# A change to a kernel

A Trainium2 kernel in raw Bass. Each change is traced through the code before it is run; then its result is given, and at the end why.

## The inputs

From the reference program:

~~~python
D_MODEL = 1024
BATCH = 1
SEQ = 512
DEPTH = 2
GRID_W = 64
CTX_LEN = 256
N_Q_HEADS = 8
N_KV_HEADS = 2
HEAD_DIM = 64
ATTN_WIDTH = N_Q_HEADS * HEAD_DIM
KV_WIDTH = N_KV_HEADS * HEAD_DIM
Q_BLOCK = 128
ROPE_THETA = 10000.0
POOL_WINDOWS = (2, 4, 8, 16)
N_POOL_GROUPS = 4
POOL_GROUP_DIM = 128
POOL_WIDTH = N_POOL_GROUPS * POOL_GROUP_DIM
MIX_IN_WIDTH = ATTN_WIDTH + 2 * KV_WIDTH + POOL_WIDTH
MIX_OUT_WIDTH = ATTN_WIDTH + POOL_WIDTH
CONV_WIDTH = D_MODEL
CONV_K = 3
N_EXPERTS = 16
EXPERT_FF = 1024
CAPACITY_FACTOR = 2
NORM_EPS = 1e-6
DEEPNORM_ALPHA = (2 * DEPTH) ** 0.25
DEEPNORM_BETA = (8 * DEPTH) ** -0.25
LRU_WIDTH = D_MODEL // 2
LRU_BLOCKS = 8
LRU_BLOCK = LRU_WIDTH // LRU_BLOCKS
CONV_WIDTH_2 = 4
LRU_C = 8.0
RET_HEADS = 8
RET_DIM = 64
RET_WIDTH = RET_HEADS * RET_DIM
RET_CHUNK = 128
RET_THETA = 10000.0
AB_IN = 2 * LRU_WIDTH + 4 * RET_WIDTH
AB_OUT = LRU_WIDTH + RET_WIDTH
NSA_HEADS = 16
NSA_KV_GROUPS = 4
NSA_HEAD_DIM = 64
CMP_LEN = 32
SLC_LEN = 64
def setup_inputs(seed=0):
    out = dict(first_inputs(seed))
    for name, value in second_inputs(seed + 1).items():
        if name != "x":
            out[name + "_2"] = value
    return out
def setup_inputs(seed=0):
    import zlib
    import numpy as np
    out = dict(_drawn_inputs(seed))
    spreads = {}
    factors = {'ctx': 8.0,
     'c_ctx': 3.017,
     'b_mod': 5.708,
     'q_norm_g': 8.0,
     'k_norm_g': 8.0,
     'pool_scale': 8.0,
     'attn_norm_2': 5.291,
     'gate_a_b_2': 8.0,
     'gate_x_b_2': 8.0,
     'cmp_pe_k_2': 64.0,
     'cmp_pe_v_2': 64.0,
     'ffn_norm_2': 5.931,
     'final_norm_2': 32.632}
    for name, (base, spread) in spreads.items():
        noise = np.random.default_rng([zlib.crc32(name.encode()), seed]).standard_normal(out[name].shape)
        drawn = base * np.exp(spread * noise) if base else spread * noise
        out[name] = __import__('jax').numpy.asarray(drawn.astype(out[name].dtype))
    for name, factor in factors.items():
        out[name] = (out[name] * factor).astype(out[name].dtype)
    return out
~~~

## The kernel

This version passes the check below. Parts that the changes do not touch are left out, as marked.

~~~python
from contextlib import ExitStack
from itertools import islice
import numpy as np
import concourse.bass as bass
from concourse import mybir
F32 = mybir.dt.float32
F32R = mybir.dt.float32r
ALU = mybir.AluOpType
ACT = mybir.ActivationFunctionType
AX = mybir.AxisListType.X
P = 128
D = 1024
S = 512
NT = S // P
# ... lines 15 to 17 left out
E = 16
# ... lines 19 to 24 left out
N_CMP = (S - 32) // 16 + 1
HALF = 512
# ... lines 27 to 37 left out
class Lane:
# ... lines 39 to 43 left out
    def wait_ge(self, sem, value):
        if value > self.seen.get(sem.name, 0):
            self.seen[sem.name] = value
            self.eng.wait_ge(sem, value)
# ... lines 48 to 55 left out
        self.k.note(("end", stage, self.name), self.sem, self.n)
# ... lines 57 to 62 left out
        self.holder, self.turn = [None] * 8, {}
    def take(self, T, job, ring=(0, 8), n=1):
        lo, hi = ring
        at = -(-self.turn.get(ring, 0) // n) * n
        self.turn[ring] = at + n
        i = lo + at % (hi - lo)
        for b in range(i, i + n):
            if self.holder[b] is not None:
                freed = self.k.every("free", *self.holder[b])
                assert freed or self.k.counting, self.holder[b]
                for sem, value in freed:
                    T.wait_ge(sem, value)
            self.holder[b] = job
        self.place[job] = (i, n)
        return self.of(job)
    def of(self, job):
        i, n = self.place[job]
        return self.ap[:, i, :] if n == 1 else self.ap[:, i:i + n, :]
class Arena:
    def __init__(self, nc, offset, words):
        self.nc, self.offset, self.words, self.at, self.made = nc, offset, words, 0, 0
    def place(self, at, shape, dtype=F32):
# ... lines 85 to 148 left out
class Units:
    def __init__(self, k, plan):
        self.k, self.plan = k, plan
        self.n0 = k.n_units
# ... lines 153 to 158 left out
        for key, src, _ in self.plan:
# ... lines 160 to 163 left out
        key, src, take = self.plan[i]
# ... lines 165 to 168 left out
    def hi(self, A, i):
        view, hi, lo = self.views(i)
        A.wait_ge(*self.k.at("landed", self.plan[i][0]))
        A.wait_ge(*self.k.at("unit used", self.n0 + i - 2))
        act(A, hi, view, ACT.Copy, ("unit hi", self.n0 + i))
    def lo(self, V, i):
        view, hi, lo = self.views(i)
        key = self.plan[i][0]
        V.wait_ge(*self.k.at("landed", key))
        V.wait_ge(*self.k.at("unit hi", self.n0 + i))
        done = [("weights used", key)] if self.last_of[key] == i else []
        tt(V, lo, view, hi.bitcast(F32), ALU.subtract, ("unit split", self.n0 + i), *done)
    def ready(self, T, i):
        T.wait_ge(*self.k.at("unit split", self.n0 + i))
        return self.views(i)[1:]
def tt(V, out, a, b, op, *names):
    V.wait_ge(*V.last())
    V.eng.tensor_tensor(out, a, b, op).then_inc(*V.mark(*names))
# ... lines 187 to 192 left out
def stt(V, out, a, s, b, op0, op1, *names):
    V.wait_ge(*V.last())
    V.eng.scalar_tensor_tensor(out, a, s, b, op0, op1).then_inc(*V.mark(*names))
# ... lines 196 to 204 left out
def copy(V, out, in_, *names):
    V.wait_ge(*V.last())
    V.eng.tensor_copy(out, in_).then_inc(*V.mark(*names))
def act(A, out, in_, fn, *names, **kw):
    A.wait_ge(*A.last())
    A.eng.activation(out, in_, fn, **kw).then_inc(*A.mark(*names))
# ... lines 211 to 215 left out
def mm(T, out, lhsT, rhs, start, stop, *names):
    ins = T.eng.matmul(out, lhsT, rhs, start=start, stop=stop)
    if names:
        ins.then_inc(*T.mark(*names))
# ... lines 220 to 272 left out
        self.T, self.V, self.A, self.G, self.Y = (
            Lane(self, n, self.sem(f"{n}_done")) for n in ("pe", "dve", "act", "pool", "sync"))
        self.psum = Psum(self, ctx.enter_context(nc.psum_tensor("psum", [P, 8, HALF], F32))[:, :, :])
# ... lines 276 to 305 left out
    def at(self, *name):
        got = self.table.get(name)
        if got is None:
            assert self.counting or name[0] == "unit used" and name[1] < 0, name
            return self.T.sem, 0
        assert len(got) == 1, name
        return got[0]
# ... lines 313 to 318 left out
        if key not in self.load_sems:
# ... lines 320 to 338 left out
def chunk_units(name, w, c0, c1, n0, n1):
    plan = []
    for p0 in range(c0, c1, 8):
        p1 = min(p0 + 8, c1)
# ... lines 343 to 350 left out
def feature_bank(k, T, units, i, j, x, job, last, ring=(0, 8), chunk=None):
    hi, lo = units.ready(T, i)
    s = slice(j * P, (j + 1) * P)
    bank = k.psum.take(T, job, ring)
# ... lines 355 to 361 left out
def feature_pe(k, T, units, x, job, chunk=None):
    at = 0
# ... lines 364 to 368 left out
def token_pe(k, T, units, tiles, job, width, total, ring=(0, 8), between=None):
# ... lines 370 to 372 left out
        hi, lo = units.ready(T, i)
# ... lines 374 to 400 left out
    def act(self, A):
        k, m = self.k, self.mods[0]
        A.wait_ge(*k.at("cond zero"))
        A.wait_ge(*k.at("loaded", "cond"))
        for i in range(2):
            act(A, m["cond"][:, :, i], m["raw"][:, i, :], ACT.Silu, ("cond", i))
class Modulation(Nothing):
# ... lines 408 to 411 left out
        self.key = ("mod", layer)
        self.steps = self.HALVES
    def pool(self, G):
        d, cols = self.k.dram, self.m["bias_cols"]
# ... lines 416 to 421 left out
    def products(self, T, j, ring=None):
# ... lines 423 to 426 left out
        bank = k.psum.take(T, (*self.key, j), ring or self.ring)
# ... lines 428 to 434 left out
    def sums(self, T, i, ring=None):
# ... lines 436 to 438 left out
        bank = k.psum.take(T, (*self.key, "sum", i), ring or self.ring)
# ... lines 440 to 443 left out
    def part_out(self, lane, j, before=None):
# ... lines 445 to 453 left out
    def sum_out(self, V, i):
        k = self.k
        V.wait_ge(*k.at("full", *self.key, "sum", i))
        bank = k.psum.of((*self.key, "sum", i)).rearrange("p (n g r) -> p n r g", n=4, g=4)
        cols = self.m["cols"][:, 4 * i:4 * i + 4, :]
# ... lines 459 to 527 left out
def spread_pe(k, T, key, diag, ring=(0, 7)):
    for half in range(2):
        T.wait_ge(*k.at("diag", key))
        T.wait_ge(*k.at("ones"))
        bank = k.psum.take(T, (key, "spread", half), ring)
# ... lines 533 to 535 left out
class PostNorm(Nothing):
    alone, reader = False, None
    POOLED = NT - 2
    def __init__(self, k, key, gate_cols, gain_name, bias_name, layer):
        self.k, self.key, self.gate_cols, self.layer = k, key, gate_cols, layer
        self.names = gain_name, bias_name
        self.row, self.diag = k.arena(D), k.arena(NC, P)
# ... lines 543 to 559 left out
        job = (self.key, "out", t, half)
# ... lines 561 to 565 left out
    def z_of(self, t, half=None):
        z = self.z[:, t % self.z.shape[1], :]
        return z if half is None else z[:, half * HALF:(half + 1) * HALF]
    def stats(self, V, t):
        k = self.k
        b = t % self.mv.shape[1]
        if t >= self.z.shape[1]:
            V.wait_ge(*k.at("full", self.reader, "turn", t - self.z.shape[1], 1))
            V.wait_ge(*k.at(self.key, "norm", t - self.z.shape[1]))
        for half in range(2):
# ... lines 576 to 581 left out
    def finish(self, V, t):
        b = t % self.mv.shape[1]
        V.wait_ge(*self.k.at(self.key, "root", t))
        recip(V, self.r[:, b, :], self.r[:, b, :])
        stt(V, self.mv[:, b, 1:2], self.mv[:, b, 0:1], -1.0, self.r[:, b, :], ALU.mult, ALU.mult, (self.key, "shift", t))
    def gained(self, V, t):
        k = self.k
        V.wait_ge(*k.at(self.key, "norm", t))
        if t == 0:
            V.wait_ge(*k.at("loaded", f"{self.key}_gain"))
        tt(V, k.h[:, t, :], self.normed(t), self.gain, ALU.mult, (self.key, "gained", t))
        if t >= self.POOLED or self.alone:
            tt(V, k.h[:, t, :], k.h[:, t, :], self.bias, ALU.add, (self.key, "h", t))
    def normed(self, t):
        self.k.V.wait_ge(*self.k.at(self.reader, "h split", t))
# ... lines 597 to 601 left out
    def norm_act(self, A, t):
        b = t % self.mv.shape[1]
        self.root_act(A, t)
        A.wait_ge(*self.k.at(self.key, "shift", t))
        self.normal(A, t, self.r[:, b, :], self.mv[:, b, 1:2])
# ... lines 607 to 609 left out
    def normal(self, A, t, scale, bias):
        act(A, self.k.h[:, t, :], self.z_of(t), ACT.Identity, (self.key, "norm", t), scale=scale, bias=bias)
    def norm_pool(self, G, t):
        k = self.k
        if t < self.POOLED:
            G.wait_ge(*k.at(self.key, "gained", t))
# ... lines 616 to 622 stand in the diff
        self.k, self.key, self.layer = k, key, layer
        self.names = gain_name, bias_name
        self.gain, self.bias, self.z = memory.gain, memory.bias, memory.z
        self.st, self.mv, self.r = memory.st, memory.mv, memory.r
    def combine(self, V, t, half):
        job = (self.key, "out", t, half)
        V.wait_ge(*self.k.at("full", *job))
        return self.k.psum.of(job)
# ... lines 631 to 645 stand in the diff
            job = (self.key, "out", t, half)
            names = [("free", *job)] + ([(self.key, "norm", t)] if half else [])
            act(A, self.z_of(t, half), self.k.psum.of(job), ACT.Identity, *names, scale=scale, bias=bias)
def project_out_sync(k, Y, key, w):
    for half in range(2):
        k.ring.load(Y, (key, half), rows(w, 0, NC, half * HALF, (half + 1) * HALF))
def project_out_tile(k, T, key, xT, t, ring=(0, 7), halves=(0, 1)):
    for half in halves:
        T.wait_ge(*k.at("landed", (key, half)))
        w = k.ring.pieces[(key, half)]
        job = (key, "out", t, half)
        bank = k.psum.take(T, job, ring)
# ... lines 658 to 662 left out
class MixerOut(Nothing):
    def __init__(self, k, key, before, m, w, xT, gain, bias, layer, heads=False, rest=None):
        self.k, self.key, self.before, self.w, self.xT, self.heads = k, key, before, w, xT, heads
        self.norm = PostNorm(k, key, m["cols"][:, 16:24, 0], gain, bias, layer)
        self.next = None
        self.rest = rest
    def sync(self, Y):
# ... lines 670 to 673 left out
        own = self.w[0:HALF].rearrange("(i g d) n -> i d g n", i=2, g=4)
        for half in range(2):
# ... lines 676 to 704 left out
    def act(self, A):
        self.k.fence(A, self.before)
        self.norm.spread(A, 0)
        for t in range(NT - 1):
            self.norm.norm_act(A, t)
            self.next.split_act(A, t)
            for q in range(2):
                self.next.turned_out(A, t, q)
            self.next.part_out(A, t)
        for q in range(2):
            self.next.turned_out(A, NT - 1, q)
        self.norm.root_act(A, NT - 1)
        A.end(self.key)
        self.next.exp_act(A)
        self.norm.normal_act(A, NT - 1)
        self.next.split_act(A, NT - 1)
# ... lines 721 to 752 left out
def rotate(V, x0, x1, out0, out1, cos, sin, tmp, shape, read=(), done=()):
    n, heads, half = shape
# ... lines 755 to 772 left out
class AttnInputs(Nothing):
    KEY = "attn in"
    KV, FILL, TURN, Q = (0, 3), (2, 4), (0, 2), (4, 8)
    NK = (CTX + S) // P
    PAD = 16
    def __init__(self, k, m, first, cat):
        self.k, self.m, self.first = k, m, first
# ... lines 780 to 789 left out
        self.half = k.arena.place(cat + 6 * S, (2, HALF))
        first.parts = self.inv
# ... lines 792 to 870 left out
        for i, (n0, n1) in enumerate(((0, 4), (4, self.NK))):
# ... lines 872 to 890 left out
        for half in range(2):
# ... lines 892 to 913 left out
        for i, (n0, n1) in enumerate(((0, 4), (4, self.NK))):
# ... lines 915 to 929 left out
        at = 0 if what == "k" else 16 + 16 * what[1]
        return self.st[:, at:at + n]
    def root(self, A, what, n):
        s = self.stat(what, n)
        A.wait_ge(*self.k.at("mean square", what))
        act(A, s, s, ACT.Sqrt, ("root", what))
    def dve(self, V):
        k, m, f = self.k, self.m, self.first
        cols = m["cols"]
        for i in range(2):
            self.kv_units.lo(V, i)
        for half in range(2):
# ... lines 942 to 957 left out
        V.wait_ge(*k.at("root", "k"))
# ... lines 959 to 974 left out
        for h in range(2):
            st = self.stat(("q", h), 16)
            V.wait_ge(*k.at("root", ("q", h)))
# ... lines 978 to 994 left out
    def turn(self, V, x, t0, tiles, heads, *names):
# ... lines 996 to 1001 left out
class Attention(Nothing):
# ... lines 1003 to 1009 left out
        k.arena.at = inputs.heads_end
# ... lines 1011 to 1020 left out
    def pool(self, G):
# ... lines 1022 to 1027 left out
        for g in range(4):
# ... lines 1029 to 1035 left out
            means, own = x.dbl[:, (g + 1) % 2, 0:S], x.pad[:, g, PAD:PAD + S]
# ... lines 1037 to 1046 left out
        last = len(self.steps)
# ... lines 1048 to 1066 left out
        for i, bank, at, n0, n1 in ((0, 0, 0, 0, 512), (1, 1, 256, 0, 256), (1, 2, 0, 256, self.N), (0, 1, 0, 512, self.N)):
# ... lines 1068 to 1089 left out
        job = ("pt", n, i, k0)
# ... lines 1091 to 1101 left out
        for job in ((n, 0, 0), (n, 0, 4), (n, 1, 0)):
# ... lines 1103 to 1105 left out
        bank = k.psum.of(("values", g))
# ... lines 1107 to 1115 left out
    def act(self, A):
        k = self.k
        k.fence(A, AttnInputs.KEY)
        act(A, self.sum[:, self.BUFS - 1, 0:1], k.ones[:, 0:1], ACT.Exp)
        last = len(self.steps)
        for n in range(last + 3):
            if 2 <= n < last + 2:
                self.turned(A, n - 2, 0, 0)
            if n < last:
                b = n % self.BUFS
                A.wait_ge(*k.at("max", n))
                if n >= self.BUFS:
                    A.wait_ge(*k.at("full", "pt", n - self.BUFS, 1, 0))
                for i in range(2):
                    act(A, self.prob[:, b, i, :], self.score_view(n)[:, i, :], ACT.Exp,
                        *([("exp", n), ("free", "scores", n)] if i else []),
                        bias=self.neg[:, b, i:i + 1], scale=1.0, accum_out=self.sum[:, b, i:i + 1])
            if self.last_of_group(n - 3):
                g = self.steps[n - 3][0]
                A.wait_ge(*k.at("full", "values", g))
                act(A, self.m["catT"][:, g, :], k.psum.of(("values", g)), ACT.Copy, ("free", "values", g))
            if (g := self.pool_step(n - 1)) is not None:
                A.wait_ge(*k.at("full", "p out", g))
                act(A, self.m["catT"][:, 4 + g, :], k.psum.of(("p out", g)), ACT.Copy, ("free", "p out", g),
                    scale=self.p_scale[:, g:g + 1])
            if 2 <= n < last + 2:
                self.turned(A, n - 2, 1, 0)
            self.filler.step_act(A, n)
        A.end(self.KEY)
# ... lines 1145 to 1147 left out
        last = len(self.steps)
# ... lines 1149 to 1160 left out
    def normalise(self, V, n):
        b = n % self.BUFS
        sm, pr = self.sum[:, b, :], self.prob[:, b]
# ... lines 1164 to 1167 left out
    for wait in ready:
        T.wait_ge(*wait)
    for c in range(NC):
        job = (key, "turn", c)
        bank = k.psum.take(T, job)
        for t in range(NT):
            tr(T, k, bank[:, t * P:(t + 1) * P], src[:, t, c * P:(c + 1) * P], *([("full", *job)] if t == NT - 1 else []))
class ShortConv(Nothing):
    KEY = "conv"
    def __init__(self, k, m, experts):
        self.k, self.m, self.experts, self.before = k, m, experts, experts.end_key
# ... lines 1179 to 1181 left out
        k.arena.at = experts.work_at
# ... lines 1183 to 1186 left out
        self.norm = experts.norm
        self.gain, self.bias, self.scale, self.shift = (k.arena.place(experts.cols_at + 8 * i, (NC,)) for i in range(4))
        w = k.dram["w_conv_in"]
        plans = [column_units(("conv_in", part), w, part * D, (part + 1) * D) for part in (1, 2, 0)]
        self.units = Units(k, [u for three in zip(*plans) for u in three])
        k.arena.at = top
# ... lines 1193 to 1198 left out
    def pe(self, T):
        k = self.k
        banks = []
        for t in range(NT):
            T.wait_ge(*k.at(self.before, "norm", t))
            for c in range(2 * t + 2):
                first = t if c < 2 * t else 0
# ... lines 1206 to 1215 left out
    def act(self, A):
        k = self.k
        A.wait_ge(*k.at("end", self.before, "pe"))
        self.units.hi(A, 0)
        A.wait_ge(*k.at("conv scales"))
        for c in range(0, NC, 2):
            A.wait_ge(*k.at("conv shifted", c))
            act(A, self.uT[0][:, c, :], self.tmp[:, c % 4, :], ACT.Copy, ("conv u hi", c))
            A.wait_ge(*k.at("full", self.KEY, "turn", c + 1))
            if c >= 4:
                A.wait_ge(*k.at("conv u", c - 3))
            act(A, self.tmp[:, (c + 1) % 4, :], k.psum.of((self.KEY, "turn", c + 1)), ACT.Identity,
                ("free", self.KEY, "turn", c + 1), ("conv shifted", c + 1), scale=self.scale[:, c + 1:c + 2], bias=self.shift[:, c + 1:c + 2])
            A.wait_ge(*k.at("conv shifted", c + 1))
            act(A, self.uT[0][:, c + 1, :], self.tmp[:, (c + 1) % 4, :], ACT.Copy, ("conv u hi", c + 1))
        for n in range(len(self.units)):
            if n + 1 < len(self.units):
                self.units.hi(A, n + 1)
            if n % 3 == 2:
                for j in range(2):
                    i = 2 * (n // 3) + j
                    A.wait_ge(*k.at("full", "conv", "c", i))
                    if i >= 2:
                        A.wait_ge(*k.at("free", "conv", "x", i - 2))
                    act(A, self.c_sb[:, j, :], k.psum.of(("conv", "c", i)), ACT.Copy, ("free", "conv", "c", i))
        A.end(self.KEY)
    def scales(self, V):
        k, cols = self.k, self.m["cols"]
# ... lines 1244 to 1251 left out
    def shifted(self, V, c):
        k = self.k
        V.wait_ge(*k.at("full", self.KEY, "turn", c))
# ... lines 1255 to 1280 left out
    def gate(self, V, i):
# ... lines 1282 to 1286 left out
        ts(V, y, z[:, b, 0:S], self.taps[:, 0, i:i + 1], None, ALU.mult, None)
        stt(V, y, z[:, b, 1:S + 1], self.taps[:, 1, i:i + 1], y, ALU.mult, ALU.add)
        stt(V, y, z[:, b, 2:S + 2], self.taps[:, 2, i:i + 1], y, ALU.mult, ALU.add)
# ... lines 1290 to 1296 stand in the diff
    ROUTING = (0, 3)
    def __init__(self, k, layer, m, before, rest=None):
        self.k, self.layer, self.before, self.rest = k, layer, before, rest
        self.key = ("experts", layer)
        self.end_key = f"scatter{layer}"
        cols = m["cols"]
        self.shift, self.scale, self.gate_cols = cols[:, 24:32, 0], cols[:, 32:40, 0], cols[:, 40:48, 0]
        place, at = k.arena.place, k.arena.at
        self.xeT = place(at, (E // 2, NC, P))
        self.high = place(at, (E // 2, NC, P), F32R)
# ... lines 1307 to 1311 left out
        self.aff, self.rank, self.slot_gate, self.mx, self.best = (
            place(small, (NT, E)), place(small + 64, (NT, E)), place(small + 128, (E,)), place(small + 144, (NT,)),
            place(small + 152, (8,)))
# ... lines 1315 to 1319 left out
        self.slotsT = place(parts, (8, S), F32R)
        onehot = parts + 2 * NT * D
# ... lines 1322 to 1324 left out
        self.pick, self.part, self.shifted, self.logits = (
            place(w + 448, (E,)), place(w + 464, (2, P)), place(w + 720, (NT, E)), place(w + 784, (NT, E)))
# ... lines 1327 to 1330 left out
        self.onehot = [place(onehot + g * NT * HALF, (NT, HALF), F32R) for g in range(2)]
# ... lines 1332 to 1340 left out
        self.row = place(work + 4 * D, (D,))
        assert self.cols_at + 4 * NC <= k.arena.words
        self.norm = SumNorm(k, self.end_key, self, "ln_ffn_g", "ln_ffn_b", layer)
        self.after = self.source = None
    def low_of(self, pair):
        return self.low[min(pair // 2, 2)][:, pair % 2 if pair < 4 else pair - 4, :]
    def order(self):
        jobs = [(t, half) for t in range(NT) for half in range(2)]
        for e in range(E):
            yield "up", e
            if e == 1:
                yield "flip", 0
                yield "rows", 1
                yield "gates", (0, 0)
                yield "turned", 1
            if e == 2:
                yield "gates", (0, 1)
            if e in (3, 5):
                yield "rows", (e + 1) // 2
                yield "gates", (0, (e + 1) // 2)
# ... lines 1361 to 1366 stand in the diff
                yield "flip", e
            if e in (7, 8):
                yield from (("slots", t) for t in (2 * e - 14, 2 * e - 13))
            if e == 8:
                yield from (("gates", (1, pr)) for pr in range(4))
            if 9 <= e <= 12:
# ... lines 1373 to 1381 stand in the diff
        T.wait_ge(*k.at(self.before, "sum", t, q))
        job = (key, "turn", t, q)
        bank = k.psum.take(T, job, (0, 7))
# ... lines 1385 to 1402 left out
        k, key = self.k, self.key
        bank = k.psum.take(T, (key, "rows"), (7, 8))
# ... lines 1405 to 1407 left out
        k, key = self.k, self.key
# ... lines 1409 to 1412 left out
    def logits_pe(self, T, t):
        k, key = self.k, self.key
        T.wait_ge(*k.at(key, "router"))
        for q in range(2):
            T.wait_ge(*k.at("free", key, "turn", t, q))
        bank = k.psum.take(T, (key, "part", t), (0, 7))
# ... lines 1419 to 1424 left out
        k, key = self.k, self.key
# ... lines 1426 to 1430 left out
        k, key = self.k, self.key
        T.wait_ge(*k.at(key, "pick"))
        T.wait_ge(*k.at("free", key, "part", t))
        bank = k.psum.take(T, (key, "logits", t), (0, 7))
        mm(T, bank[:, 0:E], self.part[:, t % 2, :], self.pick, True, True, ("full", key, "logits", t))
    def logits_dve(self, V, t):
        k, key = self.k, self.key
# ... lines 1438 to 1441 left out
        k, key = self.k, self.key
        if t >= 2:
            lane.wait_ge(*k.at("full", key, "part", t - 2))
        job = (key, "turn", t, q)
# ... lines 1446 to 1454 left out
    def pool_row(self, G, t):
        k, key = self.k, self.key
        hi = self.h_parts[0][:, t, :]
        G.wait_ge(*k.at(key, "h hi", t))
        G.wait_ge(*G.last())
        G.eng.tensor_tensor(self.h_parts[1][:, t, :], k.h[:, t, :], hi.bitcast(F32), ALU.subtract).then_inc(
# ... lines 1461 to 1498 left out
    def pe(self, T):
        k, key = self.k, self.key
        T.wait_ge(*k.at(key, "aff"))
        bank = k.psum.take(T, (key, "affT"), self.ROUTING)
# ... lines 1503 to 1528 left out
    def act(self, A):
        k, key = self.k, self.key
        A.wait_ge(*k.at("full", self.before, "out", NT - 1, 1))
        for c in range(NC):
            act(A, self.diag[:, c, :], k.ident, ACT.Copy, *([("diag", self.end_key)] if c == NC - 1 else []),
                scale=self.gate_cols[:, c:c + 1])
        if self.rest:
            self.rest.rest_act(A)
        for half in range(2):
            A.wait_ge(*k.at("full", self.end_key, "spread", half))
            act(A, self.row[:, half * HALF:(half + 1) * HALF], k.psum.of((self.end_key, "spread", half)), ACT.Copy,
                ("free", self.end_key, "spread", half))
        self.rows_act(A, 0)
# ... lines 1542 to 1559 stand in the diff
            after.chunks_act(A)
            after.units.hi(A, 1)
        A.end(self.end_key)
    def nothing(self, lane, e):
        pass
    def dve(self, V):
        k, key = self.k, self.key
        mx, aff = self.mx, self.aff
# ... lines 1568 to 1599 left out
        for t in range(NT):
            self.is_slot(V, 0, t, 2, E // 2)
        for t in range(NT):
            self.is_slot(V, 1, t, 0, E // 2)
        for what, e in self.order():
            {"slots": self.slots_dve, "up": self.up_dve, "down": self.down_dve, "gates": self.gates_dve, "rows": self.rows_dve, "turned": self.turned_dve,
             "gather": self.gather_dve, "back": self.back_dve}.get(what, self.nothing)(V, e)
        after = self.after
        self.norm.norms_dve(V, after)
        if after:
# ... lines 1610 to 1617 stand in the diff
        k = self.k
        G.wait_ge(*k.at(self.end_key, "back", 0, NT - 1, 1))
        if self.conv:
            self.conv.load_norm(G)
        G.wait_ge(*k.at(self.end_key, "back", 1, NT - 1, 1))
        self.norm.pool_loads(G)
        if self.after:
            k.loads(G, "norm_gains", k.norm_gains)
# ... lines 1626 to 1631 stand in the diff
           self.k.slot_ids.unsqueeze(1).to_broadcast([P, e1 - e0, CAP]),
           self.rank[:, t, 8 * g + e0:8 * g + e1].unsqueeze(2).to_broadcast([P, e1 - e0, CAP]), ALU.is_equal,
           (self.key, "onehot", g, t, e0))
    def rows_pe(self, T, p):
        k, key = self.k, self.key
        own = slice(p * P, (p + 1) * P)
        for half in range(2):
            job = (key, "rows", p, half)
            bank = k.psum.take(T, job, (0, 8) if p else self.ROUTING)
            for t in range(NT):
                T.wait_ge(*k.at(key, "onehot", 0, t, 2 if p else 0))
                T.wait_ge(*k.at(key, "h hi", t))
                T.wait_ge(*k.at(key, "h split", t))
# ... lines 1645 to 1656 left out
    def rows_out(self, lane, p, half):
        job = (self.key, "rows", p, half)
        lane.wait_ge(*self.k.at("full", *job))
        if p >= 2:
            lane.wait_ge(*self.k.at(self.key, "y split", 2 * p - 3))
# ... lines 1662 to 1687 left out
    def gather_pe(self, T, c):
# ... lines 1689 to 1691 left out
        for t in range(NT):
            T.wait_ge(*k.at(self.key, "onehot", 1, t, 0))
            for i, part in enumerate(self.h_parts):
                end = t == NT - 1 and i == 1
                mm(T, bank, part[:, t, long_chunk(c)], self.onehot[1][:, t, :], t == 0 and i == 0, end,
                   *([("full", *job)] if end else []))
    def gates_pe(self, T, job):
        k, key = self.k, self.key
# ... lines 1700 to 1705 stand in the diff
               t == 0, t == NT - 1, *([("full", key, "gates", *job)] if t == NT - 1 else []))
    def gates_dve(self, V, job):
        k, key = self.k, self.key
# ... lines 1709 to 1715 stand in the diff
            T.wait_ge(*k.at("free", key, "gather", NC - 1))
            job = (key, "slots", t, g)
            bank = k.psum.take(T, job)
            for i in range(4):
                tr(T, k, bank[:, i * P:(i + 1) * P], self.onehot[g][:, t, i * P:(i + 1) * P].bitcast(F32),
# ... lines 1721 to 1731 left out
    def up_pe(self, T, e):
# ... lines 1733 to 1735 left out
        for w in ("w_exp_gate", "w_exp_up"):
            bank = k.psum.take(T, (key, w, e))
            for c in range(NC):
                if w == "w_exp_gate" and c % 4 == 0 and e in (0, 2, 4, 6):
                    T.wait_ge(*k.at("free", key, "pair", e // 2, c // 4))
# ... lines 1741 to 1788 left out
    def y_parts(self, e):
        q, pair = slice(64 * (e % 2), 64 * (e % 2) + 64), e // 2
        hi = self.high[q, pair]
        lo, y = [x.rearrange("p (c n) -> p c n", c=NC) for x in (self.low_of(pair)[q, :], self.y[q, :])]
        return hi, lo, y, self.slot_gate[q, e:e + 1]
    def flip_act(self, A, e):
        k, key = self.k, self.key
        A.wait_ge(*k.at("full", key, "hid", e))
        if e >= 2:
            A.wait_ge(*k.at("full", key, "down", e - 2))
        act(A, self.hidT[:, e % 2], k.psum.of((key, "hid", e)).rearrange("p (a b) -> p a b", a=4), ACT.Copy, ("free", key, "hid", e))
        if e:
# ... lines 1801 to 1813 stand in the diff
        k, key = self.k, self.key
        q = slice(64 * (e % 2), 64 * (e % 2) + 64)
        V.wait_ge(*k.at("full", key, "down", e))
# ... lines 1817 to 1860 stand in the diff
        V.wait_ge(*k.at("full", *name))
        if i == 0:
            stt(V, hv, hv, ALPHA, k.psum.of(name), ALU.mult, ALU.add, ("free", *name), (self.end_key, "back", *job))
        else:
            tt(V, hv, hv, k.psum.of(name), ALU.add, ("free", *name), (self.end_key, "back", *job))
class Normed:
# ... lines 1867 to 1876 left out
    def mean(self, V, t0, t1):
        V.wait_ge(*self.k.at(self.key, "square", t1 - 1))
        inverse_root_a(V, self.r[:, t0:t1], self.r[:, t0:t1], 1.0 / D, (self.key, "mean", t1 - 1))
    def root(self, A, t0, t1):
        A.wait_ge(*self.k.at(self.key, "mean", t1 - 1))
        act(A, self.r[:, t0:t1], self.r[:, t0:t1], ACT.Sqrt, (self.key, "root", t1 - 1))
    def diagonals(self, V, t0, t1):
        k = self.k
        V.wait_ge(*k.at(self.key, "root", t1 - 1))
        recip(V, self.r[:, t0:t1], self.r[:, t0:t1])
        for t in range(t0, t1):
            ts(V, self.diag[:, t, :], k.ident, self.r[:, t:t + 1], None, ALU.mult, None, (self.key, "diag", t))
# ... lines 1889 to 1911 left out
    def hi(self, A, t):
        k = self.k
        A.wait_ge(*k.at("loaded", "norm_gains"))
        for c in range(NC):
            job = (self.key, "turn", t, c // 4)
            A.wait_ge(*k.at("full", *job))
            act(A, self.dst[0][:, c, t * P:(t + 1) * P], k.psum.of(job)[:, c % 4 * P:(c % 4 + 1) * P], ACT.Copy,
                (self.key, "hi", t, c), scale=self.gain[:, c:c + 1])
# ... lines 1920 to 1927 left out
    def lo(self, V, t):
        k = self.k
        V.wait_ge(*k.at("loaded", "norm_gains"))
        for c in range(NC):
            job, s = (self.key, "turn", t, c // 4), slice(t * P, (t + 1) * P)
            V.wait_ge(*k.at(self.key, "hi", t, c // 4 * 4 + 3))
            names = [("free", *job)] if c % 4 == 3 else []
            if t == NT - 1:
                names.append((self.key, "x", c))
            stt(V, self.dst[1][:, c, s], k.psum.of(job)[:, c % 4 * P:(c % 4 + 1) * P], self.gain[:, c:c + 1],
                self.dst[0][:, c, s].bitcast(F32), ALU.mult, ALU.subtract, *names)
# ... lines 1939 to 1945 left out
    def chunks_act(self, A):
        k = self.k
        A.wait_ge(*k.at("loaded", "norm_gains"))
        for c in range(NC):
            A.wait_ge(*k.at("full", self.key, "turn", c))
# ... lines 1951 to 2008 left out
    def act(self, A):
        self.k.fence(A, self.before)
        self.after.units.hi(A, 0)
        for t in range(NT):
            self.after.tile_act(A, t)
        A.end(self.key)
    def pool(self, G):
        G.end(self.key)
class SplitOut(ResidualOut):
# ... lines 2018 to 2047 left out
    def tile(self, T, t, half):
# ... lines 2049 to 2051 left out
        T.wait_ge(*k.at(self.key, "x split", t))
        for c in range(NC):
            T.wait_ge(*k.at(self.key, "weights split", 4 * half + c // 2))
# ... lines 2055 to 2091 left out
    def act(self, A):
        self.k.fence(A, self.before)
        self.input_hi(A, 1)
        for i in range(4):
            self.weights_hi(A, i)
        self.input_hi(A, 2)
        self.input_hi(A, 3)
        for i in range(4, 8):
            self.weights_hi(A, i)
        self.input_hi(A, 0)
        self.after.units.hi(A, 0)
        for t in range(NT):
            self.after.tile_act(A, t)
        A.end(self.key)
class Swiglu(Nothing):
    GROUP = 12
    def __init__(self, k, layer, before, ring):
# ... lines 2109 to 2117 left out
        for f0 in range(0, NF, self.GROUP):
# ... lines 2119 to 2121 left out
            down = [Units(k, chunk_units(("w2", layer, half), w2, f0, f1, half * HALF, (half + 1) * HALF)) for half in range(2)]
# ... lines 2123 to 2150 left out
    def act(self, A):
        self.k.fence(A, self.before)
        todo = islice(self.all_units(), 2, None)
        before = None
        for f0, f1, up, down in self.groups:
            for n in range(len(up)):
                if f0 or n:
                    self.next_hi(A, todo)
                if n % 2:
                    for b in range(2):
                        self.gate_act(A, f0, n, b, before)
            for half in range(2):
                for i in range(len(down[half])):
                    self.next_hi(A, todo)
            before = (self.key, "out", f0, 1, NT - 1)
        self.after.tail_act(A)
        A.end(self.key)
# ... lines 2168 to 2175 left out
    def gate_act(self, A, f0, n, b, before):
        k = self.k
        gate = self.up_job(f0, n - 1, b)
        j = f0 + n // 2 * 2 + b
        A.wait_ge(*k.at("full", *gate))
# ... lines 2181 to 2213 left out
    def gate_dve(self, V, f0, n, b, before):
        k = self.k
        gate, up = self.up_job(f0, n - 1, b), self.up_job(f0, n, b)
        j = f0 + n // 2 * 2 + b
        V.wait_ge(*k.at("free", *gate))
# ... lines 2219 to 2236 left out
class Recurrent(Nothing):
# ... lines 2238 to 2240 left out
    FILL, O, TURNED = (0, 2), (2, 3), (3, 4)
# ... lines 2242 to 2369 left out
    def project_pe(self, T, part, t, half):
        k = self.k
        T.wait_ge(*k.at("landed", (self.KEY, half)))
        T.wait_ge(*k.at(self.KEY, "weights split", part, half))
        high, low = self.weights(part, half)
# ... lines 2375 to 2377 left out
        for c in range(4):
            i = 4 * part + c
            T.wait_ge(*k.at(self.KEY, "x split", i))
# ... lines 2381 to 2391 left out
    def weights_hi(self, A, part, half):
# ... lines 2393 to 2395 left out
        A.wait_ge(*k.at("unit used", u.n0 + part))
        act(A, self.weights(part, half)[0], k.ring.pieces[(self.KEY, half)][:, 4 * part:4 * part + 4, :], ACT.Copy,
            (self.KEY, "weights hi", part, half))
    def weights_lo(self, V, part, half):
        k = self.k
        high, low = self.weights(part, half)
# ... lines 2402 to 2459 left out
    def act(self, A):
# ... lines 2461 to 2512 left out
        for p in range(4):
# ... lines 2514 to 2517 left out
            A.wait_ge(*k.at("ret mean square", p))
# ... lines 2519 to 2537 left out
    def dve(self, V):
# ... lines 2539 to 2541 left out
        for phase in range(-2, 12):
# ... lines 2543 to 2568 left out
            if phase == 6:
                for j in range(4):
                    r, i, u = self.r[:, j, :], self.i[:, j, :], self.u[:, j, :]
                    V.wait_ge(*k.at("lru root", j))
# ... lines 2573 to 2664 left out
    def scaled(self, V, p):
# ... lines 2666 to 2670 left out
        V.wait_ge(*k.at("ret root", p))
# ... lines 2672 to 2681 left out
class SparseInputs(Nothing):
    KEY = "nsa in"
    BUFS = 8
    def __init__(self, k, before):
# ... lines 2686 to 2711 left out
        first = dict(q0=0, q1=512, s=1536, w=2048, g=2560)
# ... lines 2713 to 2740 left out
    def pe(self, T):
# ... lines 2742 to 2758 left out
        T.wait_ge(*k.at("nsa gates"))
# ... lines 2760 to 2917 left out
    def compress_dve(self, V, i):
        k = self.k
        places = [(slice(32 * j, 32 * j + N_CMP), self.vc[:, j, :]) for j in range(4)] if i else [(slice(0, N_CMP), self.cmp_tm)]
        for p in range(2):
            V.wait_ge(*k.at("full", "cmp down", i, p))
# ... lines 2923 to 2930 left out
class SparseAttention(Nothing):
# ... lines 2932 to 2954 left out
    def first(self, n):
# ... lines 2956 to 3008 left out
    def transposes(self, T, n):
# ... lines 3010 to 3012 left out
        pr = self.prob_view(n)
# ... lines 3014 to 3078 left out
    def act(self, A):
        k = self.k
        k.fence(A, SparseInputs.KEY)
        last = len(self.units)
        for n in range(last + 4):
            if n >= 4 and self.last(n - 4):
                self.values_out(A, *self.units[n - 4][:2])
            if n < last:
                self.exps(A, n)
            if 2 <= n < last + 2:
                self.turned(A, n - 2, 0)
                if self.late(n - 2):
                    self.turned(A, n - 2, 1)
        A.end(self.KEY)
# ... lines 3093 to 3095 left out
    def exps(self, A, n):
# ... lines 3097 to 3099 left out
        pr, sc = self.prob_view(n), self.scores_view(n)
# ... lines 3101 to 3129 left out
    def maxima(self, V, n):
# ... lines 3131 to 3135 left out
        if branch == 0:
# ... lines 3137 to 3143 left out
            pr = self.prob_view(n)[:, :, 0:N_CMP]
# ... lines 3145 to 3151 left out
    def normalise(self, V, n):
# ... lines 3153 to 3155 left out
        pr = self.prob_view(n)
        gates = self.x.gates[:, t, :].rearrange("p (a g r b) -> p b g a r", a=2, g=2, b=3)[:, branch]
        V.wait_ge(*k.at("nsa exp", n))
        if branch == 0:
            sm = self.sum[:, b, :]
            pr = pr[:, :, 0:N_CMP]
# ... lines 3162 to 3175 left out
class Final(Nothing):
# ... lines 3177 to 3184 left out
    def tail_act(self, A):
        for t in range(NT):
            A.wait_ge(*self.k.at(self.before, "h", t))
            act(A, self.scaled[:, t, :], self.k.h[:, t, :], ACT.Square, ("final square", t), accum_out=self.r[:, t:t + 1])
            A.wait_ge(*self.k.at("final mean", t))
            act(A, self.r[:, t:t + 1], self.r[:, t:t + 1], ACT.Sqrt, ("final root", t))
    def tail_dve(self, V, add):
# ... lines 3192 to 3194 left out
        for t in range(NT):
# ... lines 3196 to 3200 left out
            V.wait_ge(*k.at("final root", t))
# ... lines 3202 to 3209 left out
def plan(k, out):
# ... lines 3211 to 3222 left out
    first = FirstModulation(k, 0, m0, AttnInputs.FILL)
# ... lines 3224 to 3258 left out
    q_at, n0 = last + 2 * NC * S, second_ffn.norm.units.n0
# ... lines 3260 to 3304 left out
def kernel(**inputs):
# ... lines 3306 to 3328 left out
    for name, v in a.items():
        v = np.ascontiguousarray(v)
        arrays[f"in_{name}"] = v
        dram[name] = nc.dram_tensor(f"in_{name}", v.shape, F32, kind="ExternalInput").ap()
# ... lines 3333 to 3336 left out
~~~

## The check

Each version is built for the chip and then run in the instruction-level simulator with its race detector on. The run must end, and the outputs must be finite and agree with the reference within bounds. A version can fail by a data race, a semaphore race, a deadlock, NaN or inf, wrong values, a read of memory that it has not written, or a refusal by the build. The simulator fills memory that was never written with NaN and refuses most reads of bytes that still belong to an earlier tile.

## Change 1, to the kernel above

~~~diff
--- before.py
+++ after.py
@@ -616,7 +616,6 @@
             G.wait_ge(*G.last())
             G.eng.tensor_tensor(k.h[:, t, :], k.h[:, t, :], self.bias, ALU.add).then_inc(*G.mark((self.key, "h", t)))
 class SumNorm(PostNorm):
-    POOLED = NT - 1
     def normed(self, t):
         return self.z_of(t)
     def __init__(self, k, key, memory, gain_name, bias_name, layer):
@@ -631,15 +630,14 @@
     def norms_dve(self, V, after=None):
         for t in range(NT):
             self.stats(V, t)
+            if after and t == NT - 1:
+                after.mean(V, 0, 1)
+                after.diagonals(V, 0, 1)
+            elif after and t:
+                self.gained(V, t - 1)
             self.finish(V, t)
-            if not after:
-                continue
-            if t == NT - 1:
-                after.mean(V, 0, 1)
-            if t:
-                self.gained(V, t - 1)
         if after:
-            after.diagonals(V, 0, 1)
+            self.gained(V, NT - 2)
             self.gained(V, NT - 1)
     def normal(self, A, t, scale, bias):
         for half in range(2):
@@ -1290,7 +1288,7 @@
         V.wait_ge(*k.at("full", "conv", "b", i))
         tt(V, y, y, k.psum.of(("conv", "b", i)), ALU.mult, ("free", "conv", "b", i))
 class Experts(Nothing):
-    PARTS = ((0, 4), (4, 6), (6, 8))
+    PARTS = ((0, 4), (4, 6))
     AHEAD = 6
     BESIDE = (3, 4, 4, 5, 6, 6, 7, 7)
     conv = None
@@ -1361,6 +1359,8 @@
             yield from (("gather", c) for c in range(NC) if self.BESIDE[c] == e)
             if e in (3, 5):
                 yield "turned", (e + 1) // 2
+            if e == E - 1:
+                yield from (("plus", j) for j in jobs[:2])
             if e:
                 yield "down", e - 1
             if e:
@@ -1373,9 +1373,9 @@
                 yield from (("back", (0, *j)) for j in jobs[2 * (e - 9):2 * (e - 8)])
             if e in (13, 14):
                 yield from (("back", (1, *j)) for j in jobs[4 * (e - 13):4 * (e - 12)])
-        yield from (("plus", j) for j in jobs[:2])
+        yield from (("plus", j) for j in jobs[2:4])
         yield "down", E - 1
-        yield from (("plus", j) for j in jobs[2:self.AHEAD])
+        yield from (("plus", j) for j in jobs[4:self.AHEAD])
         yield from (("back", (2, *j)) for j in jobs)
     def turn_pe(self, T, t, q):
         k, key = self.k, self.key
@@ -1542,18 +1542,18 @@
         self.turned_act(A, 0)
         for what, e in self.order():
             {"slots": self.slots_act, "up": self.up_act, "flip": self.flip_act, "rows": self.rows_act, "turned": self.turned_act}.get(what, self.nothing)(A, e)
-        self.down_act(A, E - 1)
         after = self.after
         for t in range(NT):
-            if after and t == NT - 1:
+            self.norm.norm_act(A, t)
+            if after and t == 0:
+                after.units.hi(A, 0)
+            if after and t == NT - 2:
                 A.wait_ge(*k.at("end", self.end_key, "pe"))
                 after.square(A, 0)
-            self.norm.norm_act(A, t)
+                after.root(A, 0, 1)
         if after:
-            after.root(A, 0, 1)
             after.square(A, 1)
             after.square(A, 2)
-            after.units.hi(A, 0)
             after.root(A, 1, 3)
             after.square(A, 3)
             after.root(A, 3, 4)
@@ -1610,8 +1610,8 @@
             for t0, t1 in ((1, 3), (3, 4)):
                 after.mean(V, t0, t1)
                 after.diagonals(V, t0, t1)
-            after.units.lo(V, 0)
             after.chunks_dve(V)
+            V.wait_ge(*k.at("unit split", after.units.n0))
             after.units.lo(V, 1)
         V.end(self.end_key)
     def pool(self, G):
@@ -1626,6 +1626,7 @@
             G.wait_ge(*k.at("loaded", f"{self.end_key}_gain"))
             for t in range(NT):
                 self.norm.norm_pool(G, t)
+            self.after.units.lo(G, 0)
         G.end(self.end_key)
     def is_slot(self, V, g, t, e0, e1):
         tt(V, self.onehot[g][:, t, e0 * CAP:e1 * CAP].rearrange("p (e j) -> p e j", j=CAP),
@@ -1700,6 +1701,15 @@
         g, pr = job
         bank = k.psum.take(T, (key, "gates", *job))
         pair = 4 * g + pr
+        if pair == E // 2 - 1:
+            for e in range(2):
+                for half in range(2):
+                    for t in range(NT):
+                        end = t == NT - 1
+                        mm(T, bank[64 * half:64 * half + 64, 2 * e:2 * e + 2],
+                           self.onehot[g][:, t, pr * P + 64 * e:pr * P + 64 * e + 64].bitcast(F32), self.aff[:, t, 2 * pair:2 * pair + 2],
+                           t == 0, end, *([("full", key, "gates", *job)] if end and e and half else []))
+            return
         for t in range(NT):
             T.wait_ge(*k.at(key, "onehot", g, t, 0 if g or pr == 0 else 2))
             mm(T, bank[:, 0:2], self.onehot[g][:, t, pr * P:(pr + 1) * P].bitcast(F32), self.aff[:, t, 2 * pair:2 * pair + 2],
@@ -1709,7 +1719,8 @@
         g, pr = job
         pair = 4 * g + pr
         V.wait_ge(*k.at("full", key, "gates", *job))
-        copy(V, self.slot_gate[:, 2 * pair:2 * pair + 2], k.psum.of((key, "gates", *job))[:, 0:2], ("free", key, "gates", *job))
+        own = slice(0, 4, 3) if pair == E // 2 - 1 else slice(0, 2)
+        copy(V, self.slot_gate[:, 2 * pair:2 * pair + 2], k.psum.of((key, "gates", *job))[:, own], ("free", key, "gates", *job))
     def slots_pe(self, T, t):
         k, key = self.k, self.key
         for g in range(2):
@@ -1801,13 +1812,9 @@
             self.down_act(A, e - 1)
     def down_act(self, A, e):
         k, key = self.k, self.key
+        if e >= E - 2:
+            return
         hi, lo, y, gate = self.y_parts(e)
-        if e == E - 1:
-            for half in range(2):
-                s = slice(4 * half, 4 * half + 4)
-                A.wait_ge(*k.at(key, "y", e, half))
-                act(A, hi[:, s], y[:, s], ACT.Copy, (key, "y hi", e, half), scale=gate)
-            return
         A.wait_ge(*k.at("free", key, "down", e))
         act(A, hi, y, ACT.Copy, (key, "y hi", e), scale=gate)
     def down_dve(self, V, e):
@@ -1817,44 +1824,60 @@
         for half in range(2):
             V.wait_ge(*k.at("free", self.end_key, "spread", half))
             rows_, cols = slice(64 * half, 64 * half + 64), slice(half * HALF, (half + 1) * HALF)
-            tt(V, self.y[q, cols], k.psum.of((key, "down", e))[rows_, :], self.row[rows_, cols], ALU.mult, (key, "y", e, half),
-               *([("free", key, "down", e)] if half else []))
+            names = [(key, "y", e, half)] + ([("free", key, "down", e)] if half else [])
+            out, bank, row = self.y[q, cols], k.psum.of((key, "down", e))[rows_, :], self.row[rows_, cols]
+            if e >= E - 2:
+                stt(V, out, bank, self.slot_gate[rows_, e:e + 1], row, ALU.mult, ALU.mult, *names)
+            else:
+                tt(V, out, bank, row, ALU.mult, *names)
+        if e >= E - 2:
+            return
         hi, lo, y, gate = self.y_parts(e)
-        if e == E - 1:
-            for half in range(2):
-                s = slice(4 * half, 4 * half + 4)
-                V.wait_ge(*k.at(key, "y hi", e, half))
-                stt(V, lo[:, s], y[:, s], gate, hi[:, s].bitcast(F32), ALU.mult, ALU.subtract, (key, "y split", e, half))
-            return
         V.wait_ge(*k.at(key, "y hi", e))
         stt(V, lo, y, gate, hi.bitcast(F32), ALU.mult, ALU.subtract, (key, "y split", e))
     def back_pe(self, T, job):
         k = self.k
         i, t, half = job
+        if i == len(self.PARTS):
+            name = (self.end_key, "out", t, half)
+            if 2 * t + half >= self.AHEAD:
+                self.plus_pe(T, (t, half))
+            T.wait_ge(*k.at(self.key, "y", E - 1, half))
+            mm(T, k.psum.of(name), self.slotsT[:, E // 2 - 1, t * P:(t + 1) * P].bitcast(F32), self.y[:, half * HALF:(half + 1) * HALF],
+               False, True, ("full", *name))
+            return
         p0, p1 = self.PARTS[i]
-        T.wait_ge(*k.at(self.key, "y split", 2 * p1 - 1, *([half] if p1 == E // 2 else [])))
+        T.wait_ge(*k.at(self.key, "y split", 2 * p1 - 1))
         T.wait_ge(*k.at("free", self.key, "slots", t, 0))
         T.wait_ge(*k.at("free", self.key, "slots", t, 1))
-        last = i == len(self.PARTS) - 1
-        name = (self.end_key, "out", t, half) if last else (self.end_key, "part", *job)
-        if last and 2 * t + half >= self.AHEAD:
-            self.plus_pe(T, (t, half))
-        bank = k.psum.of(name) if last else k.psum.take(T, name)
+        name = (self.end_key, "part", *job)
+        self.pairs_pe(T, k.psum.take(T, name), p0, p1, t, half, True, ("full", *name))
+    def pairs_pe(self, T, bank, p0, p1, t, half, first, *names):
         for pair in range(p0, p1):
             s = self.slotsT[:, pair, t * P:(t + 1) * P]
             end = pair == p1 - 1
-            mm(T, bank, s, self.high[:, pair, 4 * half:4 * half + 4, :], pair == p0 and not last, False)
-            mm(T, bank, s, self.low_of(pair)[:, half * HALF:(half + 1) * HALF], False, end, *([("full", *name)] if end else []))
+            mm(T, bank, s, self.high[:, pair, 4 * half:4 * half + 4, :], pair == p0 and first, False)
+            mm(T, bank, s, self.low_of(pair)[:, half * HALF:(half + 1) * HALF], False, end and bool(names), *(names if end else ()))
     def plus_pe(self, T, job):
         k = self.k
         t, half = job
         T.wait_ge(*k.at(self.end_key, "back", 1, t, half))
-        bank = k.psum.take(T, (self.end_key, "out", t, half))
+        i = 2 * t + half
+        if i == 0:
+            self.first_bank = k.psum.turn[0, 8]
+        own = {4: 7, 5: 3, 6: 2, 7: 6}.get(i)
+        if own is None:
+            bank = k.psum.take(T, (self.end_key, "out", t, half))
+        else:
+            b = (self.first_bank + own) % 8
+            bank = k.psum.take(T, (self.end_key, "out", t, half), (b, b + 1))
         mm(T, bank, k.ident, k.h[:, t, half * HALF:(half + 1) * HALF], True, False)
+        T.wait_ge(*k.at(self.key, "y split", E - 3))
+        self.pairs_pe(T, bank, E // 2 - 2, E // 2 - 1, t, half, False)
     def back_dve(self, V, job):
         k = self.k
         i, t, half = job
-        if i == len(self.PARTS) - 1:
+        if i == len(self.PARTS):
             return
         name = (self.end_key, "part", *job)
         hv = k.h[:, t, half * HALF:(half + 1) * HALF]
~~~

### Trace

1. Inventory, in diff order.
   - `SumNorm.POOLED` falls from 3 to the inherited 2, so tile 2's bias add moves from Pool to DVE.
   - `norms_dve` reorders `gained`, `mean`, `diagonals` and `finish`.
   - `PARTS` loses (6, 8).
   - `order` issues "plus" earlier.
   - `act` drops `down_act(15)` and moves `units.hi(A, 0)`, `square` and `root`.
   - `units.lo(·, 0)` moves from DVE to Pool.
   - `gates_pe` writes four columns for pair 7, of which `gates_dve` reads columns 0 and 3.
   - `down_act` and `down_dve` treat experts 14 and 15 specially, and `y` becomes a matmul operand.
   - `back_pe`, `pairs_pe` and `plus_pe` get a new split of pairs and explicit PSUM banks.

2. Bias add. Does tile 2 get two adds or none? `norm_pool` acts for `t < self.POOLED`, so t = 0, 1. `gained` adds on DVE for `t >= self.POOLED`, so t = 2, 3. Each `(key, "h", t)` has one producer. DVE waits for the gain at t = 0. The bias load's naming is in left-out lines; DVE already added the bias at t = 3 behind that same wait.

3. DVE against ACT in the norm.
   - DVE: stats 0, finish 0; stats 1, gained 0, finish 1; stats 2, gained 1, finish 2; stats 3, mean(0,1), diagonals(0,1), finish 3, gained 2, gained 3.
   - ACT: norm 0, unit hi 0, norm 1, norm 2, PE end, square 0, root(0,1), norm 3.
   - `mean(0,1)` needs square 0, which needs h 0: gained 0, then Pool. ACT's root needs that mean, and DVE reaches it after stats 3, which needs only PE output. Finish 3 needs ACT's root of tile 3, issued after root(0,1), which comes back before it. No cycle.
   - Afterwards square 2 needs h 2 from gained 2, and `mean(1,3)` follows gained 3, which needs norm 3. ACT issues norm 3 first.

4. Statistics buffers. Could stats t overwrite `mv` or `r` that ACT reads for t-2? Before stats 3, gained 1 in trip 2 waited for norm 1; before stats 2, gained 0 in trip 1 waited for norm 0. Two buffers suffice.

5. PE's waits in `plus`. The first comes in trip e = 15 and waits for "y split" 13. DVE writes it in down 13, trip 14, after ACT's "y hi" 13 inside `flip_act(14)`. That needs "full hid 14", which PE issues before trip 15. "back" 1 for tile 0 was issued in trip 13. The wait is satisfiable.

6. Banks. With F the turn value at plus 0, takes are plus 0 at F, plus 1 at F+1, down 14 at F+2, hid 15 at F+3, plus 2 and 3 at F+4 and F+5, down 15 at F+6. Then own banks: i=4 takes F+7, i=5 F+3, i=6 F+2, i=7 F+6. The eight outputs thus hold eight distinct banks.
   For these own banks `take` waits for each holder's free: `w_exp_up` 15 (DVE), hid 15 (ACT, in the flip), down 14 and down 15 (DVE). None waits for a norm, so PE can end before ACT's norms. The one-bank ring gives `i = lo + at % 1 = lo`, and b+1 is at most 8. The F+3 label for hid rests on partly left-out lines, but `take` waits for whichever holder is recorded.

7. Does the next stage block on banks? Its ring pointer continues at F+7, held by output (2,0), freed by norm 2, which ACT issues before its wait for PE's end. Outputs of tile 3 are freed by norm 3, which step 3 shows needs no later PE work.

8. Accumulation. Each output starts with the identity product (start True), then pair 6 high and low, then pair 7 through `y` with start False, stop True. Does an interleaved start clear it? The Trainium skill's PSUM page says a `first_mm` clears only its own bank and quadrants; the eight outputs are in distinct banks. Coverage is pairs 0-3, 4-5, 6, 7, each once.

9. Gates for pair 7. The four groups write 64 partitions by two columns, in order: e=0 lower, e=0 upper, e=1 lower, e=1 upper. The e=1 start clears bits of columns 0:2, but only bits, and those groups are complete. Column 0 is expert 14's affinity at its slots, column 3 expert 15's. `slice(0, 4, 3)` reads columns 0 and 3 into `slot_gate[:, 14:16]` on all 128 partitions. The omitted onehot waits were made by jobs (1,0) to (1,2) earlier on PE. The full mark is on the last product, and the TensorE page states that matmuls complete in program order.

10. `down_dve`, expert 14: the bank's rows 64·half, the scalar and `row` all start at the same partition, and output goes to `y[0:64, cols]`. Only one tensor input is PSUM. The gate is duplicated on both halves, as needed. Expert 15 writes `y[64:128]`. Is `y[0:64]` still being read for expert 12? DVE's low split of 12 waited for "y hi" 12 and precedes in DVE's chained order. Overwrite is ordered.

11. Final product. `slotsT[:, 7]` has expert 14's slots on 0:64 and 15's on 64:128, matching `y`. "y" 15 for a half is later in DVE's count than "y" 14 for that half. Both operands are fp32 through the bitcast, with 512 columns, one bank. `y` is unsplit, so no low part is missing.

12. Removed marks. "y hi" and "y split" for 14 and 15 vanish. The printed waiters use at most 13: back 0 uses 7, back 1 uses 11, plus 13, rows at most 5. Hidden lines cannot be judged.

13. Longer life of `y`, and overwriting of `k.h`. `gained(t)` writes h only after norm t, which waited for both outputs of t, hence PE's identity reads. `y` is now read until the last output, while z and statistics are written. Their offsets are left out; no printed overlap exists.

14. Unit 0. `hi` waits for landed and "unit used" n0-2, so the earlier unit's reads of its slot are over. Its placement relative to expert memory is left out. Pool's `lo` waits for landed and "unit hi", and subtracts SBUF fp32, legal on Pool. DVE waits for "unit split" n0 before `lo(V, 1)`, so a "weights used" mark by DVE also covers Pool's read. Landed depends on ring weights that PE consumes without ACT's norms.

15. Weighing. The riskiest access is the final read of `y`, closed for its writers by `T.wait_ge(*k.at(self.key, "y", E - 1, half))`. The remaining doubt is the unprinted placement of `y` and unit parts. Nothing printed fails, so the forecast is a pass.

Verdict before the run: it passes the check (chance of passing: 77 in 100).

### Result

The version passed the check. It also gave the right result on a Trainium2 chip.

## Why change 1 passed

A near version failed with a data race:

~~~text
RaceCondition: Single-core race (core 0)
WRITE(weight_ring) without proper synchronization with prior op READ(weight_ring) which is Pool instruction #82, but this WRITE is only synchronized with Pool instructions through #81. The current op is SDMA packets on HWDGE queue of SP (qSPDynamicHW) engines 0,1,2,3,4,5,6,7,8,9,10,11,12,13,14,15 (#236 on engine 0).
Prior Instruction I-19970 :  PL TensorTensor wait:S[pool_done]>=33 out=[dt.float32r@scratch2_50_set:[[2048, 128], [1, 2048]]] in=[dt.float32@weight_ring_set:[[12288, 128], [512, 8], [1, 256]], dt.float32@scratch1_49_set:[[2048, 128], [1, 2048]]] op=AluOpType.subtract  update:S[pool_done]++1
[cut]
~~~

From that version to this one:

~~~diff
--- before.py
+++ after.py
@@ -1612,4 +1612,5 @@
                 after.diagonals(V, t0, t1)
             after.chunks_dve(V)
+            V.wait_ge(*k.at("unit split", after.units.n0))
             after.units.lo(V, 1)
         V.end(self.end_key)
~~~

The place most easily broken is the move of `after.units.lo(·, 0)` from DVE to Pool. That call reads the landed weights straight out of `weight_ring`, and the refill of that piece is meant to follow the mark `("weights used", key)`. `Units.lo` adds that mark only at the last unit of a key. Before the change DVE ran both calls, each behind `V.wait_ge(*V.last())`, so its mark covered both reads.

With unit 0 on Pool, a DVE mark alone says nothing of Pool's read. `V.wait_ge(*k.at("unit split", after.units.n0))` restores the link: Pool's subtract completes, DVE passes, DVE's `lo(V, 1)` marks, SP's DMA writes.

The near version lacks exactly that line. Its message names a Pool `TensorTensor` subtract reading `weight_ring`, Pool instruction #82, and an SP DMA write synchronized only through #81. The read takes 256 columns out of a pitch of 512, which fits two units to a piece; that DVE's `lo(V, 1)` carries the mark is likely, since the plan and SP's wait are left out.

The rule comes from the code and the message: a slot may be refilled only after a chain of waits that includes every engine's reads. The passing version's run also gave the right result on the chip.

The trace in hindsight. The forecast was right. Step 14 decided it: it says the DVE wait for "unit split" makes "a 'weights used' mark by DVE also" cover "Pool's read", and the near version's race confirms it. Step 15 ranked the read of `y` as riskier.

One bound is loose, though not false. Step 12: "rows at most 5". `rows_out` waits for "y split" 2p-3, and p reaches 3, so the highest value is 3; the step's conclusion is unaffected.

Steps 2, 4, 6, 12, 13 and 14 leaned on left-out lines: the bias load, the buffer counts, the bank of hid 15, hidden waiters, and the placement of `y` and of the unit parts. The pass settles these doubts for the simulator.

To carry over. When one of several reads of a ring piece moves to another engine while a single completion mark stays on the first engine, check that the marking engine waits for the moved read before it gives the mark that allows the DMA refill.
